# A change to a kernel

A Trainium2 kernel in Tile. Each change is traced through the code before it is run; then its result is given, and at the end why.

## The inputs

From the reference program:

~~~python
D_MODEL = 1024
BATCH = 1
SEQ = 256
DEPTH = 2
PLE_DIM = 256
N_BRANCHES = 3
POOL_WINDOWS = (2, 4, 8, 16)
POOL_GROUPS = 4
POOL_WIDTH = D_MODEL
POOL_GROUP_DIM = POOL_WIDTH // POOL_GROUPS
ATTN_GROUPS = ((128, 1), (512, 4), (2048, 16))
ATTN_HEADS_PER_GROUP = 4
ATTN_HEADS = ATTN_HEADS_PER_GROUP * len(ATTN_GROUPS)
ATTN_HEAD_DIM = 128
ATTN_WIDTH = ATTN_HEADS * ATTN_HEAD_DIM
ATTN_OUT_WIDTH = ATTN_HEADS_PER_GROUP * ATTN_HEAD_DIM
ALIBI_MAX_BIAS = 8.0
NEG_INF = -1e30
HGRN_HEADS = 8
HGRN_HEAD_DIM = 128
HGRN_WIDTH = HGRN_HEADS * HGRN_HEAD_DIM
HGRN_CHUNK = 32
FFN_HIDDEN = ((8 * D_MODEL + 3 * 256 - 1) // (3 * 256)) * 256
IN_SIZES = (POOL_WIDTH, ATTN_WIDTH, ATTN_WIDTH, ATTN_WIDTH,
            HGRN_WIDTH, HGRN_WIDTH, HGRN_WIDTH, HGRN_WIDTH, HGRN_WIDTH,
            N_BRANCHES * D_MODEL)
IN_WIDTH = sum(IN_SIZES)
DEEPNORM_ALPHA = (2 * DEPTH) ** 0.25
DEEPNORM_BETA = (8 * DEPTH) ** -0.25
LN_EPS = 1e-5
RMS_EPS = 1e-6
def setup_inputs(seed: int = 0) -> dict:
    key = jax.random.key(seed)
    ks = jax.random.split(key, 20)
    f32 = jnp.float32
    def dense(k, shape, fan_in, scale=1.0):
        return jax.random.normal(k, shape, f32) * (scale * fan_in ** -0.5)
    def gain(k, shape):
        return 1.0 + 0.02 * jax.random.normal(k, shape, f32)
    def small(k, shape):
        return 0.02 * jax.random.normal(k, shape, f32)
    return {
        "x": jax.random.normal(ks[0], (BATCH, SEQ, D_MODEL), f32),
        "p": jax.random.normal(ks[1], (DEPTH, BATCH, SEQ, PLE_DIM), f32),
        "w_in": dense(ks[2], (DEPTH, D_MODEL, IN_WIDTH), D_MODEL),
        "pool_w": dense(ks[3], (DEPTH, POOL_GROUPS, POOL_GROUP_DIM, POOL_GROUP_DIM), POOL_GROUP_DIM),
        "pool_scale": gain(ks[4], (DEPTH, POOL_WIDTH)),
        "w_branch_a": dense(ks[5], (DEPTH, POOL_WIDTH, D_MODEL), POOL_WIDTH),
        "w_branch_b": dense(ks[6], (DEPTH, ATTN_OUT_WIDTH, D_MODEL), ATTN_OUT_WIDTH),
        "w_branch_c": dense(ks[7], (DEPTH, HGRN_WIDTH, D_MODEL), HGRN_WIDTH),
        "hgrn_lb_logits": 0.5 * jax.random.normal(ks[8], (DEPTH, 2 * HGRN_WIDTH), f32),
        "hgrn_norm_w": gain(ks[9], (DEPTH, HGRN_WIDTH)),
        "w_out": dense(ks[10], (DEPTH, D_MODEL, D_MODEL), D_MODEL, DEEPNORM_BETA),
        "ln1_g": gain(ks[11], (DEPTH, D_MODEL)),
        "ln1_b": small(ks[12], (DEPTH, D_MODEL)),
        "w_ffn_gate": dense(ks[13], (DEPTH, D_MODEL, FFN_HIDDEN), D_MODEL),
        "w_ffn_up": dense(ks[14], (DEPTH, D_MODEL, FFN_HIDDEN), D_MODEL),
        "w_ffn_down": dense(ks[15], (DEPTH, FFN_HIDDEN, D_MODEL), FFN_HIDDEN, DEEPNORM_BETA),
        "w_ple_proj": dense(ks[16], (DEPTH, PLE_DIM, D_MODEL), PLE_DIM, DEEPNORM_BETA),
        "w_ple_gate": dense(ks[17], (DEPTH, D_MODEL, D_MODEL), D_MODEL),
        "ln2_g": gain(ks[18], (DEPTH, D_MODEL)),
        "ln2_b": small(ks[19], (DEPTH, D_MODEL)),
    }
def setup_inputs(seed=0):
    import zlib
    import numpy as np
    out = dict(_drawn_inputs(seed))
    spreads = {}
    factors = {'pool_scale': 8.0, 'hgrn_lb_logits': 8.0, 'hgrn_norm_w': 8.0}
    for name, (base, spread) in spreads.items():
        noise = np.random.default_rng([zlib.crc32(name.encode()), seed]).standard_normal(out[name].shape)
        drawn = base * np.exp(spread * noise) if base else spread * noise
        out[name] = __import__('jax').numpy.asarray(drawn.astype(out[name].dtype))
    for name, factor in factors.items():
        out[name] = (out[name] * factor).astype(out[name].dtype)
    return out
~~~

## The kernel

This version passes the check below. Parts that the changes do not touch are left out, as marked.

~~~python
from contextlib import ExitStack
import concourse.bass as bass
import concourse.tile as tile
from concourse import mybir
from concourse.masks import make_identity
from concourse._compat import with_exitstack
F32 = mybir.dt.float32
F32R = mybir.dt.float32r
I32 = mybir.dt.int32
AF = mybir.ActivationFunctionType
ALU = mybir.AluOpType
AX = mybir.AxisListType
P = 128
D = 1024
S = 256
KD = D // P
DEPTH = 2
ALPHA = (2 * DEPTH) ** 0.25
LN_EPS = 1e-5
RMS_EPS = 1e-6
FFN = 2816
NF = FFN // P
HEADS = 12
DH_SCALE = 128.0 ** -0.5
C_A, C_QA, C_KA, C_VA, C_QH, C_IH, C_FF, C_FB, C_GH, C_GATE = (
    0, 1024, 2560, 4096, 5632, 6656, 7680, 8704, 9728, 10752)
K_DIST = 0
K_MASK = K_DIST + 1024
K_TRIF = K_MASK + 544
K_TRIB = K_TRIF + 64
K_EDGE = K_TRIB + 64
K_END = K_EDGE + 4 * 16
def slope(h):
    return 2.0 ** (-8.0 * (h + 1) / HEADS)
# ... lines 35 to 63 left out
            c[:, K_EDGE + 16 * g + 8 + i] = w / (S - t + h)
    return c
@with_exitstack
def trunk(ctx: ExitStack, tc: tile.TileContext, x, p, w_in, pool_w, pool_scale, w_branch_a,
          w_branch_b, w_branch_c, hgrn_lb_logits, hgrn_norm_w, w_out, ln1_g, ln1_b, w_ffn_gate,
          w_ffn_up, w_ffn_down, w_ple_proj, w_ple_gate, ln2_g, ln2_b, consts, out):
    nc = tc.nc
    V, A, PE, G = nc.vector, nc.scalar, nc.tensor, nc.gpsimd
    ctx.enter_context(tc.manual_schedule(engines={
        mybir.EngineType.Activation, mybir.EngineType.DVE, mybir.EngineType.PE}))
    cst = ctx.enter_context(tc.tile_pool(name="cst", bufs=1))
    sl = ctx.enter_context(tc.tile_pool(name="sl", bufs=1))
    wp = ctx.enter_context(tc.tile_pool(name="wp", bufs=3))
    tp = ctx.enter_context(tc.tile_pool(name="tp", bufs=1))
    sm = ctx.enter_context(tc.tile_pool(name="sm", bufs=4))
    psg = ctx.enter_context(tc.tile_pool(name="psg", bufs=4, space=bass.MemoryType.PSUM))
    pst = ctx.enter_context(tc.tile_pool(name="pst", bufs=4, space=bass.MemoryType.PSUM))
    def slot(tag, shape, dt=F32):
        return sl.tile(shape, dt, tag=tag, name=tag)
    def work(shape, dt=F32):
        return tp.tile(shape, dt, tag="w", bufs=7, name="w")
    def misc(shape, dt=F32):
        return tp.tile(shape, dt, tag="m", bufs=4, name="m")
    def half2k(shape, dt=F32):
        return tp.tile(shape, dt, tag="h", bufs=10, name="h")
    def small(shape, tag):
        return sm.tile(shape, F32, tag=tag, name=tag)
    def gbank():
        return psg.tile([P, 512], F32, tag="g", name="g")
    def tbank():
        return pst.tile([P, 512], F32, tag="t", name="t")
    def f(ap):
        return ap.bitcast(F32)
    ident = cst.tile([P, P], F32, name="ident")
    make_identity(nc, ident)
    xt = slot("x", [P, 2, D])
    def load_x(t, hf):
        cs = slice(512 * hf, 512 * hf + 512)
        nc.sync.dma_start(out=xt[:, t, cs], in_=x[0, t * P:(t + 1) * P, cs])
    chunks = []
    def cols(w, c0):
        chunks.append((w[:, c0:c0 + 256].rearrange("(k p) c -> p k c", p=P), 8))
    def blk(w, r0, c0):
        chunks.append((w[r0:r0 + 512, c0:c0 + 512].rearrange("(k p) c -> p k c", p=P), 4))
    def rws(w, r0):
        chunks.append((w[r0:r0 + 256, :].rearrange("(k p) c -> p k c", p=P), 2))
    for l in range(DEPTH):
        def both(*c0s):
            for c0 in c0s:
                blk(w_in[l], 0, c0)
                blk(w_in[l], 512, c0)
# ... lines 115 to 130 left out
        for n in range(2):
            for k in range(2):
                blk(w_in[l], 512 * k, C_GATE + 1024 + 512 * n)
            blk(w_branch_b[l], 0, 512 * n)
        chunks.append((pool_w[l].rearrange("g (k p) c -> p (g k) c", p=P), 8))
        for n in range(2):
            for k in range(2):
# ... lines 138 to 151 left out
    NCH = len(chunks)
    raw, split = {}, {}
    pos = {"dma": 0, "split": 0, "use": 0}
    def dma_begin():
        i = pos["dma"]
        src, k = chunks[i]
        t = wp.tile([P, k, 2048 // k], F32, tag="raw", name="raw")
        raw[i] = t
        pos["dma"] += 1
        return k, lambda ks: nc.sync.dma_start(out=t[:, ks, :], in_=src[:, ks, :])
    def dma_chunk():
        if pos["dma"] < NCH:
            k, load = dma_begin()
            load(slice(0, k))
    def split_begin():
        i = pos["split"]
        k = chunks[i][1]
        t = raw.pop(i)
        hi = wp.tile([P, k, 2048 // k], F32R, tag="whi", name="whi")
        lo = wp.tile([P, k, 2048 // k], F32R, tag="wlo", name="wlo")
        split[i] = (hi, lo)
        pos["split"] += 1
        def hi_part(ks):
            A.activation(out=hi[:, ks, :], in_=t[:, ks, :], func=AF.Copy)
        def lo_part(ks):
            V.tensor_tensor(out=lo[:, ks, :], in0=t[:, ks, :], in1=f(hi[:, ks, :]), op=ALU.subtract)
            if ks.stop == k:
                dma_chunk()
        return k, hi_part, lo_part
    late = []
    def flush():
        if late:
            late.pop()()
    def split_chunk():
        flush()
        if pos["split"] < NCH:
            late.append(split_later())
    def split_later():
        k, hi_part, lo_part = split_begin()
        hi_part(slice(0, k))
        return lambda: lo_part(slice(0, k))
    def use_chunk():
        if pos["use"] == pos["split"] - 1:
            flush()
        i = pos["use"]
        pos["use"] += 1
        return split.pop(i)
    log = []
    tasks = []
    busy = []
    asleep = set()
    gated = set()
    credit = [0]
    live = [0]
    held = [0]
    scored = [0]
    def resume(t):
        try:
            c = next(t[1])
        except StopIteration:
            tasks.remove(t)
            return None
        if c is None:
            asleep.add(id(t))
        return c
    def amid(width=4):
        for t in tasks[:width]:
            if id(t) in asleep:
                asleep.discard(id(t))
                resume(t)
    def background(budget=3000, width=4):
        turn = 0
        credit[0] = min(credit[0] + budget, max(budget, 3000))
        while credit[0] > 0:
            act = [t for t in tasks[:width] if id(t) not in asleep]
            if not act:
                return
            t = act[turn % len(act)]
            turn += 1
            credit[0] -= resume(t) or 0
    def room(n):
        c = 0
        while held[0] + n > 10:
            amid()
            background(1000)
            c += 1
            assert c < 1000
        held[0] += n
        if c:
            log.append((pos["use"], "room", c))
    def banks_for(n):
        while live[0] + n > 4:
            yield None
        live[0] += n
    def free(n):
        live[0] -= n
    def finish(kind):
        n = 0
        while any(t[0] == kind for t in tasks):
            amid(8)
            background(10 ** 9, 8)
            n += 1
            assert n < 1000
        if n:
            log.append((pos["use"], kind, n))
    pend = []
    def step_end(then=None, budget=3000, banks=1, need=0):
        background(budget)
        if then is not None:
            pend.append((then, banks, need))
        while pend:
            fn, _, n = pend[0]
            if held[0] + n > 10 and sum(e[1] for e in pend) <= 2:
                break
            pend.pop(0)
            if n:
                room(n)
            fn()
        split_chunk()
    def mm3(ps, a, b, first, last):
        (ah, al), (bh, bl) = a, b
        PE.matmul(ps, lhsT=ah, rhs=bh, start=first, stop=False)
        PE.matmul(ps, lhsT=ah, rhs=bl, start=False, stop=False)
        PE.matmul(ps, lhsT=al, rhs=bh, start=False, stop=last)
    def gemm_cols(w, act, ps, nk=8, m0=0, nm=2):
        for m in range(nm):
            if m == 1:
                amid()
            for k in range(nk):
                ms = slice((m0 + m) * P, (m0 + m + 1) * P)
                mm3(ps[:, m * S:(m + 1) * S], (w[0][:, k, ms], w[1][:, k, ms]),
                    act(k), k == 0, k == nk - 1)
    def gemm_wide(w, ps):
        for m in range(2):
            ms = slice(m * P, (m + 1) * P)
            for k in range(KD):
                wide = (ps[m], w[0][:, k, ms], xx[:, k].rearrange("p a t -> p (a t)"))
                narrow = (ps[m][:, 0:S], w[1][:, k, ms], xx[:, k, 0, :])
                for i, (o, a, b) in enumerate((wide, narrow) if k == 0 else (narrow, wide)):
                    PE.matmul(o, lhsT=a, rhs=b, start=k == 0 and i == 0, stop=k == KD - 1 and i == 1,
                              skip_group_check=True)
    def joined(ps, dst):
        for m in range(2):
            A.activation(out=dst[:, m, :], in_=ps[m][:, 0:S], func=AF.Copy)
            V.tensor_tensor(out=dst[:, m, :], in0=dst[:, m, :], in1=ps[m][:, S:2 * S], op=ALU.add)
    def xk(k):
        return xh[:, k, :], xl[:, k, :]
    def xtok(k, t):
        return xh[:, k, t * P:(t + 1) * P], xl[:, k, t * P:(t + 1) * P]
    def xperm(k, t):
        return xh[:, k, t:S:2], xl[:, k, t:S:2]
    def tok_part(ps, w, i, n, act, t, passes=(0, 1, 2), ks=range(4)):
        if len(passes) == 3:
            order = [(k, p) for k in ks for p in passes]
        else:
            order = [(k, p) for p in passes for k in ks]
        for k, p in order:
            (ah, al), wh, wl = act(4 * i + k, t), w[0][:, k, :], w[1][:, k, :]
            a, b = ((ah, wh), (al, wh), (ah, wl))[p]
            PE.matmul(ps, lhsT=a, rhs=b, start=i == 0 and k == 0 and p == 0,
                      stop=i == n - 1 and k == 3 and p == 2)
    def tok_block(act, evac, n=2):
        ps = [gbank(), gbank()]
        for i in range(n):
            w = use_chunk()
            for t in range(2):
                tok_part(ps[t], w, i, n, act, t)
                if t == 0:
                    amid()
            step_end((lambda: [evac(t, ps[t]) for t in range(2)]) if i == n - 1 else None, banks=2)
    def split_to(hi, lo, src, scale=None):
        if scale is None:
            A.activation(out=hi, in_=src, func=AF.Copy)
            V.tensor_tensor(out=lo, in0=src, in1=f(hi), op=ALU.subtract)
        else:
            A.activation(out=hi, in_=src, func=AF.Copy, scale=scale)
            V.scalar_tensor_tensor(out=lo, in0=src, scalar=scale, in1=f(hi), op0=ALU.mult, op1=ALU.subtract)
    def newton(out, y, v, n):
        t = small([P, n], "rs_t")
        V.tensor_tensor(out=t, in0=y, in1=y, op=ALU.mult)
        V.tensor_tensor(out=t, in0=t, in1=v, op=ALU.mult)
        V.tensor_scalar(out=t, in0=t, scalar1=-0.5, scalar2=1.5, op0=ALU.mult, op1=ALU.add)
        V.tensor_tensor(out=out, in0=t, in1=y, op=ALU.mult)
    def rsqrt(out, v, n):
        y = small([P, n], "rs_y")
        G.tensor_tensor(out=y, in0=v, in1=mhalf.to_broadcast([P, n]) if n > 1 else mhalf, op=ALU.pow)
        newton(out, y, v, n)
    def turn_x(t, hf):
        ps = tbank()
        for k in range(4):
            PE.transpose(ps[:, k * P:(k + 1) * P], xt[:, t, (4 * hf + k) * P:(4 * hf + k + 1) * P], ident)
        return ps
    def split_x(t, hf, ps, hi=True, lo=True):
        v = ps.rearrange("p (k t) -> p k t", t=P)
        ks, ts_ = slice(4 * hf, 4 * hf + 4), slice(t * P, (t + 1) * P)
        if hi:
            A.activation(out=xh[:, ks, ts_], in_=v, func=AF.Copy)
        if lo:
            V.tensor_tensor(out=xl[:, ks, ts_], in0=v, in1=f(xh[:, ks, ts_]), op=ALU.subtract)
    def transpose_x(t, hf):
        split_x(t, hf, turn_x(t, hf))
    class Norm:
        def __init__(self, t, gb, scale):
            self.t, self.gb, self.scale = t, gb, scale
            self.st = small([P, 2, 6], "ln_st")
        def add(self, hf, ps):
            dst = xt[:, self.t, 512 * hf:512 * hf + 512]
            if self.scale is None:
                V.tensor_tensor(out=dst, in0=dst, in1=ps, op=ALU.add)
            else:
                V.scalar_tensor_tensor(out=dst, in0=dst, scalar=self.scale, in1=ps, op0=ALU.mult, op1=ALU.add)
            V.bn_stats(out=self.st[:, hf, :], in_=dst)
        def rest(self, then=None):
# ... lines 365 to 370 left out
            G.tensor_tensor(out=y, in0=ve, in1=mhalf, op=ALU.pow)
            cs = [slice(512 * hf, 512 * hf + 512) for hf in range(2)]
            for c in cs:
                V.scalar_tensor_tensor(out=xt[:, t, c], in0=xt[:, t, c], scalar=mv[:, 0:1], in1=gb[:, 0, c],
                                       op0=ALU.subtract, op1=ALU.mult)
            r = small([P, 1], "ln_r")
            newton(r, y, ve, 1)
            for hf, c in enumerate(cs):
                V.scalar_tensor_tensor(out=xt[:, t, c], in0=xt[:, t, c], scalar=r, in1=gb[:, 1, c],
                                       op0=ALU.mult, op1=ALU.add)
                if then is not None:
                    then(t, hf)
    def load_gb(tag, g, b):
        t = slot(tag, [P, 2, D])
        nc.scalar.dma_start(out=t[:, 0, :], in_=g[None, :].to_broadcast([P, D]))
        nc.scalar.dma_start(out=t[:, 1, :], in_=b[None, :].to_broadcast([P, D]))
        return t
    def hgrn_task(l, hp, q, ff, kf, fb, kb, vt, gt, oh, ol):
        F, B = attF, attB
        while busy:
            yield None
        busy.append(hp)
        dg, across = None, []
        smask = kc[:, K_MASK:K_MASK + 512]
        emask = kc[:, K_MASK + 1:K_MASK + 513]
        def c32(a):
            return a.rearrange("p (h b c u) -> p (h b) c u", h=2, c=2, u=32)
        def c4(a):
            return a.rearrange("p (h b c u) -> p h b c u", h=2, c=2, u=32)
        for d in range(2):
            fwd = d == 0
            e, la = (0, 1) if fwd else (1, 0)
            ft, kt = (ff, kf) if fwd else (fb, kb)
            f0 = ft[:, 1:513]
            Ct, Rt = work([P, 512]), work([P, 512])
            if fwd:
                V.tensor_tensor_scan(out=Ct, data0=smask, data1=f0, initial=0.0, op0=ALU.max, op1=ALU.mult)
                yield 1200
                V.tensor_tensor_scan(out=Rt[:, ::-1], data0=ft[:, 2:514][:, ::-1], data1=emask[:, ::-1],
                                     initial=0.0, op0=ALU.mult, op1=ALU.max)
            else:
                V.tensor_tensor_scan(out=Ct[:, ::-1], data0=emask[:, ::-1], data1=f0[:, ::-1],
                                     initial=0.0, op0=ALU.max, op1=ALU.mult)
                yield 1200
# ... lines 415 to 417 left out
            QI, KI = work([P, 512]), work([P, 512])
            C, R, q3, k3, q2, k2 = c32(Ct), c32(Rt), c32(q), c32(kt), c32(QI), c32(KI)
            V.reciprocal(out=q2[:, :, e, :], in_=R[:, :, e, :])
            yield 1730
# ... lines 422 to 432 left out
            QL = work([P, 2, 5, 64])
            KL = None
            qb = range(1, 4) if fwd else range(0, 3)
            kb_ = range(0, 3) if fwd else range(1, 4)
            for L, blks, src, intra, own, far, fac in (
                    (QL, qb, q, QI, e, la, Ct), (KL, kb_, kt, KI, la, e, Rt)):
                if L is None:
                    L = KL = work([P, 2, 5, 64])
                b0 = blks[0]
                dst = L[:, :, 0:5:2, :].rearrange("p h b (c u) -> p h b c u", u=32)
                def v(a):
                    return c4(a)[:, :, b0:b0 + 3]
                V.tensor_tensor(out=dst[:, :, :, own, :], in0=v(src)[:, :, :, own, :],
                                in1=v(fac)[:, :, :, own, :], op=ALU.mult)
                V.tensor_tensor(out=dst[:, :, :, far, :], in0=v(intra)[:, :, :, far, :],
                                in1=tot[:, :, b0:b0 + 3, own, :].to_broadcast([P, 2, 3, 32]), op=ALU.mult)
                yield 600
            t64 = small([P, 2, 4, 1], "t64")
            V.tensor_tensor(out=t64, in0=tot[:, :, :, 0, :], in1=tot[:, :, :, 1, :], op=ALU.mult)
            for L, lo_side, sc in ((QL, not fwd, 2 if fwd else 1), (KL, fwd, 1 if fwd else 2)):
                s_pos, d_pos = (0, 1) if lo_side else (4, 3)
                V.tensor_tensor(out=L[:, :, d_pos, :], in0=L[:, :, s_pos, :],
                                in1=t64[:, :, sc, :].to_broadcast([P, 2, 64]), op=ALU.mult)
            held[0] -= 5 * d
            yield 650
            yield None
            if dg is None:
                yield from banks_for(1)
                dg = tbank()
            else:
                yield from banks_for(2)
            for h in range(2):
                for b in range(4):
                    cs = slice(h * S + 64 * b, h * S + 64 * b + 64)
                    po, co = 64 * (b % 2), d * S + (2 * h + b // 2) * 64
                    PE.matmul(dg[po:po + 64, co:co + 64], lhsT=KI[:, cs], rhs=QI[:, cs], start=True, stop=True)
            across.append((QL, KL))
            if d == 0:
                continue
            cr, lg = tbank(), tbank()
            for h in range(2):
                for t in range(2):
                    co = (2 * h + t) * 64
                    for po, (Q, K) in zip((0, 64), across):
                        PE.matmul(cr[po:po + 64, co:co + 64], lhsT=K[:, h, 4 * t, :], rhs=Q[:, h, 4 * t, :],
                                  start=True, stop=True)
            for h in range(2):
                for e, (Q, K) in enumerate(across):
                    qp = Q[:, h, 2:4, :] if e == 0 else Q[:, h, 1:3, :]
                    kp = K[:, h, 1:3, :] if e == 0 else K[:, h, 2:4, :]
                    co = (2 * h + e) * P
                    PE.matmul(lg[:, co:co + P], lhsT=kp.rearrange("p b u -> p (b u)"),
                              rhs=qp.rearrange("p b u -> p (b u)"), start=True, stop=True)
            if d == 1:
                busy.clear()
        for d, t, k in ((0, F, K_TRIF), (1, B, K_TRIB)):
            V.copy_predicated(out=t, mask=kc[:, k:k + 64].bitcast(I32)[:, None, :].to_broadcast([P, 4, 64]),
                              data=dg[:, d * S:(d + 1) * S].rearrange("p (g c) -> p g c", c=64))
            yield 330
        at = misc([P, 4, P])
        al = misc([P, 4, P])
        for hf in range(2):
            r = slice(64 * hf, 64 * hf + 64)
            A.activation(out=at[r, :, 64 * (1 - hf):64 * (1 - hf) + 64],
                         in_=cr[r, 0:256].rearrange("p (g c) -> p g c", c=64), func=AF.Copy)
            V.tensor_tensor(out=at[r, :, 64 * hf:64 * hf + 64], in0=F[r], in1=B[r], op=ALU.add)
        A.activation(out=al, in_=lg.rearrange("p (g c) -> p g c", c=P), func=AF.Copy)
        free(3)
        yield 850
        yield None
        while l not in gated:
            yield None
        yield from banks_for(1)
        po = tbank()
        for t in range(2):
            for h in range(2):
                hs = slice((2 * hp + h) * P, (2 * hp + h + 1) * P)
                o = po[:, (2 * t + h) * P:(2 * t + h + 1) * P]
                PE.matmul(o, lhsT=at[:, 2 * h + t, :], rhs=vt[:, t, hs], start=True, stop=False)
                PE.matmul(o, lhsT=al[:, 2 * h + 1 - t, :], rhs=vt[:, 1 - t, hs], start=False, stop=True)
        ms = small([P, 4], "ms")
        sq = misc([P, 512])
        for i in range(4):
            A.activation(out=sq[:, i * P:(i + 1) * P], in_=po[:, i * P:(i + 1) * P], func=AF.Square,
                         accum_out=ms[:, i:i + 1])
        V.tensor_scalar(out=ms, in0=ms, scalar1=1.0 / P, scalar2=RMS_EPS, op0=ALU.mult, op1=ALU.add)
        r = small([P, 4], "rms")
        y = small([P, 4], "rs_y")
        G.tensor_tensor(out=y, in0=ms, in1=mhalf.to_broadcast([P, 4]), op=ALU.pow)
        yield 300
        newton(r, y, ms, 4)
        yield 600
        for t in range(2):
            for h in range(2):
                hs = slice((2 * hp + h) * P, (2 * hp + h + 1) * P)
                i = 2 * t + h
                V.scalar_tensor_tensor(out=gt[:, t, hs], in0=po[:, i * P:(i + 1) * P], scalar=r[:, i:i + 1],
                                       in1=gt[:, t, hs], op0=ALU.mult, op1=ALU.mult)
            yield 800
        free(1)
        yield None
        yield from banks_for(1)
        pt = tbank()
        for h in range(2):
            hs = slice((2 * hp + h) * P, (2 * hp + h + 1) * P)
            for t in range(2):
                PE.transpose(pt[:, h * S + t * P:h * S + (t + 1) * P], gt[:, t, hs], ident)
        for h in range(2):
            k = 2 * hp + h
            nw = vec[:, 16 + 8 * l + k:17 + 8 * l + k]
            split_to(oh[:, k, :], ol[:, k, :], pt[:, h * S:(h + 1) * S], nw)
            if h == 1:
                free(1)
            yield 400
    def attn_task(j, qs, ks, va, vb, ob):
        hh = j % 2
        sj = slope(j)
        js = slice(j * P, (j + 1) * P)
        yield None
        yield from banks_for(2)
        pss = []
        for t in range(2):
            ts_ = slice(hh * S + t * P, hh * S + (t + 1) * P)
            ps = tbank()
            PE.matmul(ps[:, 0:256], lhsT=qs[0][:, ts_], rhs=ks[0][:, hh * S:(hh + 1) * S], start=True, stop=True)
            PE.matmul(ps[:, 256:384], lhsT=qs[1][:, ts_], rhs=ks[1][:, ts_], start=True, stop=True)
            PE.matmul(ps[:, 384:512], lhsT=qs[2][:, ts_], rhs=ks[2][:, ts_], start=True, stop=True)
            pss.append(ps)
        scored[0] += 1
        if scored[0] % 2 == 0:
            held[0] -= 6
        parts = []
        for t, ps in enumerate(pss):
            sc = misc([P, 512])
            mx = small([P, 1], "mx")
            V.tensor_tensor_reduce(out=sc, in0=ps, in1=kc[:, K_DIST + 512 * t:K_DIST + 512 * t + 512],
                                   scale=sj, scalar=-3.0e38, op0=ALU.subtract, op1=ALU.max, accum_out=mx)
            nm = small([P, 1], "nm")
            V.tensor_scalar(out=nm, in0=mx, scalar1=-1.0, scalar2=None, op0=ALU.mult)
            den = small([P, 1], "den")
            A.activation(out=sc, in_=sc, func=AF.Exp, bias=nm, accum_out=den)
            free(1)
            parts.append((sc, den))
            yield 900
        for sc, den in parts:
            rd = small([P, 1], "rd")
            V.reciprocal(out=rd, in_=den)
            V.tensor_scalar(out=sc, in0=sc, scalar1=rd, scalar2=None, op0=ALU.mult)
            yield 500
        pts = []
        for sc, den in parts:
            yield None
            yield from banks_for(1)
            pp = tbank()
            for i in range(4):
                PE.transpose(pp[:, i * P:(i + 1) * P], sc[:, i * P:(i + 1) * P], ident)
            pt = misc([P, 512])
            A.activation(out=pt, in_=pp, func=AF.Copy)
            free(1)
            pts.append(pt)
        yield None
        yield from banks_for(1)
        po = tbank()
        for t, pt in enumerate(pts):
            o = po[:, t * P:(t + 1) * P]
            PE.matmul(o, lhsT=va[:, 0, js], rhs=pt[:, 0:P], start=True, stop=False)
            PE.matmul(o, lhsT=va[:, 1, js], rhs=pt[:, P:2 * P], start=False, stop=False)
            PE.matmul(o, lhsT=va[:, t, 512 + j * P:512 + (j + 1) * P], rhs=pt[:, 2 * P:3 * P], start=False, stop=False)
            PE.matmul(o, lhsT=vb[:, t, js], rhs=pt[:, 3 * P:4 * P], start=False, stop=True)
        src = po[:, 0:S].rearrange("p (r i) -> p r i", r=2)
        def nat(a):
            return a.rearrange("p (i r) -> p r i", r=2)
        split_to(nat(ob[:, 0, j, :]), nat(ob[:, 1, j, :]), src)
        free(1)
        yield 400
    def pool_task(l, g, a, mix):
        while busy or scored[0] < 4 * l + 4:
            yield None
        busy.append(g)
        w = 2 << g
        h = w // 2
        cur = a
        lo = 0
        n = 272
        for s in range(g + 1):
            nxt = work([P, 2, 272])
            sh = 1 if s == 0 else 1 << (s - 1)
            l2 = lo + sh
            r2 = n if s == 0 else n - sh
            right = 0 if s == 0 else sh
            V.tensor_tensor(out=nxt[:, :, l2:r2], in0=cur[:, :, l2 - sh:r2 - sh],
# ... lines 624 to 635 left out
        yield 850
        while held[0] + 2 > 10:
            yield None
        held[0] += 2
# ... lines 640 to 647 left out
    _, load0 = dma_begin()
# ... lines 649 to 654 left out
    _, load1 = dma_begin()
# ... lines 656 to 660 left out
    kc = cst.tile([P, K_END], F32, name="kc")
    vec = cst.tile([P, 64], F32, name="vec")
    lb = cst.tile([P, 16], F32, name="lb")
    omlb = cst.tile([P, 16], F32, name="omlb")
    mhalf = cst.tile([P, 1], F32, name="mhalf")
    attF = cst.tile([P, 4, 64], F32, name="attF")
    attB = cst.tile([P, 4, 64], F32, name="attB")
    def load_constants():
        nc.sync.dma_start(out=kc, in_=consts)
        rows = tp.tile([64, P], F32, tag="h", bufs=10, name="rows")
        for i, src in enumerate((pool_scale, hgrn_norm_w)):
            nc.sync.dma_start(out=rows[16 * i:16 * i + 16, :], in_=src.rearrange("l (k p) -> (l k) p", p=P))
        nc.sync.dma_start(out=rows[32:64, :], in_=hgrn_lb_logits.rearrange("l (k p) -> (l k) p", p=P))
        psc = tbank()
        PE.transpose(psc[:, 0:64], rows, ident[0:64, 0:64])
        V.tensor_copy(out=vec, in_=psc[:, 0:64])
        lbm = cst.tile([P, 16], F32, name="lbm")
        lbe = cst.tile([P, 2, 16], F32, name="lbe")
        lbd = cst.tile([P, 16], F32, name="lbd")
        V.memset(mhalf, -0.5)
        V.tensor_tensor(out=lbm, in0=vec[:, 32:48], in1=vec[:, 48:64], op=ALU.max)
        for l in range(2):
            V.tensor_tensor(out=lbe[:, l, :], in0=vec[:, 32 + 16 * l:48 + 16 * l], in1=lbm, op=ALU.subtract)
        A.activation(out=lbe, in_=lbe, func=AF.Exp)
        V.tensor_tensor(out=lbd, in0=lbe[:, 0, :], in1=lbe[:, 1, :], op=ALU.add)
        V.reciprocal(out=lbd, in_=lbd)
# ... lines 687 to 693 left out
    for l in range(DEPTH):
        vt = slot("s4", [P, 2, D])
        gt = slot("s5", [P, 2, D])
        def ev(hf, t, ps):
            A.activation(out=vt[:, t, 512 * hf:512 * hf + 512], in_=ps, func=AF.Copy)
        if l == 0:
            still = work([P, 512])
            V.memset(still, 0.0)
            def spin(n):
                for _ in range(n):
                    PE.matmul(idle[:, 0:S], lhsT=still[:, 0:P], rhs=still[:, 0:S], start=True, stop=True)
            idle = tbank()
            spin(3)
            ps = [gbank(), gbank()]
# ... lines 708 to 711 left out
            def piece(k):
                hi_part(slice(k, k + 1))
                lo_part(slice(k, k + 1))
# ... lines 715 to 743 left out
        else:
            ws = [use_chunk() for _ in range(3)]
            ps = [[gbank(), gbank()] for _ in range(2)]
            def go(t, hf, i, passes=(0, 1, 2)):
                tok_part(ps[t][hf], ws[2 * hf + i], i, 2, xtok, t, passes)
# ... lines 749 to 767 left out
            split_chunk()
            ws.append(use_chunk())
            for t in range(2):
                go(t, 1, 1)
# ... lines 772 to 776 left out
        for hp in range(4):
# ... lines 778 to 780 left out
            def ev_q(ps=ps_q, five=five):
                q = half2k([P, 512])
                A.activation(out=q, in_=ps, func=AF.Sigmoid)
                V.tensor_tensor(out=q, in0=q, in1=ps, op=ALU.mult)
                five.append(q)
            step_end(ev_q, need=1)
            for d in range(2):
                ps = gbank()
                gemm_cols(use_chunk(), xk, ps)
                def ev_f(ps=ps, d=d, hp=hp, five=five):
                    ft, kt = half2k([P, 514]), half2k([P, 512])
                    A.activation(out=ft[:, 1:513], in_=ps, func=AF.Sigmoid)
                    V.tensor_scalar(out=ft[:, 0:514:513], in0=ft[:, 1:513:511], scalar1=1.0, scalar2=1.0,
                                    op0=ALU.max, op1=ALU.min)
                    A.activation(out=kt, in_=ps, func=AF.Sigmoid, scale=-1.0)
                    if l > 0:
                        for h in range(2):
# ... lines 798 to 803 left out
                    if d == 1:
                        tasks.append(("hgrn", hgrn_task(l, hp, *five, vt, gt, oh, ol)))
                step_end(ev_f, need=2)
            if hp == 0:
                for hf in range(2):
                    def ev(t, ps, hf=hf):
                        s = misc([P, 512])
                        A.activation(out=s, in_=ps, func=AF.Sigmoid)
                        V.tensor_tensor(out=gt[:, t, 512 * hf:512 * hf + 512], in0=ps, in1=s, op=ALU.mult)
                        if hf == 1 and t == 1:
                            gated.add(l)
                    tok_block(xtok, ev)
            for g in {1: (0, 1), 3: (2,)}.get(hp, ()):
                def ev(t, ps, g=g):
                    dst = va[:, t, 512 * g:512 * g + 512] if g < 2 else vb[:, t, :]
                    A.activation(out=dst, in_=ps, func=AF.Copy)
                tok_block(xperm, ev)
        ob = slot("s8", [P, 2, 4, S], F32R)
        for jp in range(2):
            qk = []
            for i in range(6):
                ps = gbank()
                gemm_cols(use_chunk(), xk, ps)
                def ev_qk(ps=ps, jp=jp, i=i, qk=qk):
                    t = half2k([P, 512])
                    for h in range(2):
                        A.activation(out=t[:, h * S:(h + 1) * S].rearrange("p (r i) -> p r i", r=2),
                                     in_=ps[:, h * S:(h + 1) * S].rearrange("p (i r) -> p r i", r=2),
                                     func=AF.Copy, scale=DH_SCALE / slope(2 * jp + h) if i < 3 else 1.0)
                    qk.append(t)
                    if i == 5:
                        for h in range(2):
                            tasks.append((f"attn{jp}", attn_task(2 * jp + h, qk[0:3], qk[3:6], va, vb, ob)))
                step_end(ev_qk, 3300, need=1)
        mix = {}
        for g in range(4):
            ps = gbank()
            gemm_cols(use_chunk(), xk, ps)
            def ev_a(ps=ps, g=g):
                a = half2k([P, 2, 272])
                A.activation(out=a[:, :, 8:264], in_=ps.rearrange("p (m t) -> p m t", t=S), func=AF.Copy)
                for c0 in (0, 264):
                    V.tensor_scalar(out=a[:, :, c0:c0 + 8], in0=a[:, :, 8:16], scalar1=0.0, scalar2=0.0,
                                    op0=ALU.max, op1=ALU.min)
                tasks.append(("pool", pool_task(l, g, a, mix)))
            step_end(ev_a, need=1)
        finish("hgrn")
        mg = slot("s4", [P, 2, D])
        def gate(ps, s):
            A.activation(out=s, in_=ps, func=AF.Tanh, scale=0.5)
            return s
        def branch(n, gates, act, first=False, pieces=2, then=None):
            def ev_gate(t, ps):
                gate(ps, gates[:, t, :])
            def ev(t, ps):
                s, dst = gates[:, t, :], mg[:, t, 512 * n:512 * n + 512]
                if first:
                    V.scalar_tensor_tensor(out=dst, in0=s, scalar=1.0, in1=ps, op0=ALU.add, op1=ALU.mult)
                else:
                    V.scalar_tensor_tensor(out=s, in0=s, scalar=1.0, in1=ps, op0=ALU.add, op1=ALU.mult)
                    V.tensor_tensor(out=dst, in0=dst, in1=s, op=ALU.add)
            tok_block(xtok, ev_gate)
            tok_block(act, ev, n=pieces)
        def tok_of(hi, lo):
            return lambda k, t: (hi(k)[:, t * P:(t + 1) * P], lo(k)[:, t * P:(t + 1) * P])
        for n in range(2):
            branch(n, slot("s5", [P, 2, 512]), tok_of(lambda k: oh[:, k, :], lambda k: ol[:, k, :]), first=True)
        finish("attn1")
        for n in range(2):
# ... lines 873 to 878 left out
        for g in range(4):
            ps = tbank()
            mh, ml = mix[g]
            for m in range(2):
# ... lines 883 to 893 left out
        def turn(n):
            for j in (2 * n, 2 * n + 1):
                ps = tbank()
                for k in range(2):
                    for t in range(2):
                        c0 = (2 * j + k) * P
                        PE.transpose(ps[:, k * S + t * P:k * S + (t + 1) * P], mg[:, t, c0:c0 + P], ident)
                ks = slice(2 * j, 2 * j + 2)
                v = ps.rearrange("p (k t) -> p k t", t=S)
                A.activation(out=mh[:, ks, :], in_=v, func=AF.Copy, scale=0.5)
                V.scalar_tensor_tensor(out=ml[:, ks, :], in0=v, scalar=0.5, in1=f(mh[:, ks, :]),
                                       op0=ALU.mult, op1=ALU.subtract)
        def turn_later(n):
            yield None
            turn(n)
            yield 1300
        for n in range(2):
            branch(n, slot("s8", [P, 2, 512]), tok_of(lambda k: ph[:, k, :], lambda k: pl_[:, k, :]))
            if n == 0:
                tasks.append(("turn", turn_later(0)))
        tpp = slot("s8", [P, 2, 2, S], F32R)
        tph, tpl = tpp[:, 0], tpp[:, 1]
        ps = tbank()
        for k in range(2):
            for t in range(2):
                PE.transpose(ps[:, k * S + t * P:k * S + (t + 1) * P], pT[:, t, k * P:(k + 1) * P], ident)
        split_to(tph.rearrange("p k t -> p (k t)"), tpl.rearrange("p k t -> p (k t)"), ps)
        gb = load_gb("s5", ln1_g[l], ln1_b[l])
        def rows_gemm(n, act, norms, between=None):
            banks = [[gbank(), gbank()], [gbank(), gbank()]]
            def part(i, w, t, hf, ks=(0, 1)):
                cs = slice(512 * hf, 512 * hf + 512)
                for k in ks:
                    mm3(banks[t][hf], act(2 * i + k, t), (w[0][:, k, cs], w[1][:, k, cs]),
                        i == 0 and k == 0, i == n - 1 and k == 1)
            for i in range(n - 2):
                w = use_chunk()
                for t in range(2):
                    for hf in range(2):
                        part(i, w, t, hf)
                if i == 0 and between is not None:
                    between()
                step_end()
# ... lines 937 to 945 left out
        class Handover:
# ... lines 947 to 959 left out
            def finish(self):
                self.ps = [turn_x(1, hf) for hf in range(2)]
                for hf in range(2):
                    split_x(1, hf, self.ps[hf], lo=False)
            def finish_lo(self):
                for hf in range(2):
                    split_x(1, hf, self.ps[hf], hi=False)
        finish("turn")
        norms = [Norm(t, gb, ALPHA) for t in range(2)]
# ... lines 969 to 972 left out
        for t in range(2):
            for hf in range(2):
                ps = gbank()
                cs = slice(512 * hf, 512 * hf + 512)
                for k in range(2):
                    tk = slice(t * P, (t + 1) * P)
                    mm3(ps, (tph[:, k, tk], tpl[:, k, tk]), (w[0][:, k, cs], w[1][:, k, cs]), k == 0, k == 1)
                A.activation(out=pl2[:, t, cs], in_=ps, func=AF.Copy, scale=0.5)
        def ev(hf, t, ps):
            cs = slice(512 * hf, 512 * hf + 512)
            s = gate(ps, misc([P, 512]))
            V.scalar_tensor_tensor(out=s, in0=s, scalar=1.0, in1=pl2[:, t, cs], op0=ALU.add, op1=ALU.mult)
            V.scalar_tensor_tensor(out=xt[:, t, cs], in0=xt[:, t, cs], scalar=ALPHA, in1=s,
                                   op0=ALU.mult, op1=ALU.add)
        ws = [use_chunk(), use_chunk()]
        ps = [gbank(), gbank()]
        def go(t, i, passes=(0, 1, 2)):
            tok_part(ps[t], ws[i], i, 2, xtok, t, passes)
# ... lines 991 to 1007 left out
        hs = [slot(tag, [P, 2, 4, S], F32R) for tag in ("sa", "sb", "s4", "s5", "s8")]
        hs.append(slot("s7", [P, 2, 2, S], F32R))
        for c in range(NF // 2):
            pg, pu = [gbank(), gbank()], [tbank(), tbank()]
            gemm_wide(use_chunk(), pg)
            s, u = misc([P, 2, S]), misc([P, 2, S])
            def ev_g():
                joined(pg, s)
                A.activation(out=s, in_=s, func=AF.Silu)
            def ev_u():
                joined(pu, u)
                V.tensor_tensor(out=s, in0=s, in1=u, op=ALU.mult)
                i = 2 * (c % 2)
                split_to(hs[c // 2][:, 0, i:i + 2, :], hs[c // 2][:, 1, i:i + 2, :], s)
# ... lines 1022 to 1028 left out
        def store(t, hf):
            cs = slice(512 * hf, 512 * hf + 512)
            nc.sync.dma_start(out=out[0, t * P:(t + 1) * P, cs], in_=xt[:, t, cs])
        def hact(k, t):
            a = hs[k // 4]
            tk = slice(t * P, (t + 1) * P)
            return a[:, 0, k % 4, tk], a[:, 1, k % 4, tk]
        norms = [Norm(t, gb, None) for t in range(2)]
        if not last:
            norm1 = Handover(norms, *rows_gemm(NF // 2, hact, norms))
        else:
# ... lines 1040 to 1046 left out
_INS = ['x', 'p', 'w_in', 'pool_w', 'pool_scale', 'w_branch_a', 'w_branch_b', 'w_branch_c',
        'hgrn_lb_logits', 'hgrn_norm_w', 'w_out', 'ln1_g', 'ln1_b', 'w_ffn_gate', 'w_ffn_up',
        'w_ffn_down', 'w_ple_proj', 'w_ple_gate', 'ln2_g', 'ln2_b']
_OUTS = [((1, S, D), 'float32')]
def kernel(**inputs):
    import numpy as _np
    import concourse.bacc as _bacc
    import concourse.tile as _tile
    from concourse import mybir as _mybir
    from concourse.bass_utils import run_bass_kernel_spmd as _run
    nc = _bacc.Bacc("TRN2", target_bir_lowering=False, num_devices=1)
    arrays, args = {}, []
    given = {name: inputs[name] for name in _INS}
    given["consts"] = constants()
    for name, a in given.items():
        a = _np.ascontiguousarray(a)
        arrays[f"in_{name}_dram"] = a
        args.append(nc.dram_tensor(f"in_{name}_dram", a.shape, _mybir.dt.from_np(a.dtype), kind="ExternalInput").ap())
    for i, (shape, dtype) in enumerate(_OUTS):
        dt = _mybir.dt.from_np(_np.dtype(dtype))
        args.append(nc.dram_tensor(f"out_{i}_dram", shape, dt, kind="ExternalOutput").ap())
    with _tile.TileContext(nc) as tc:
        trunk(tc, *args)
    r = _run(nc, [arrays], core_ids=[0])
    got = tuple(r.results[0][f"out_{i}_dram"] for i in range(len(_OUTS)))
    return got[0]
~~~

## The check

Each version is built for the chip and then run in the instruction-level simulator with its race detector on. The run must end, and the outputs must be finite and agree with the reference within bounds. A version can fail by a data race, a semaphore race, a deadlock, NaN or inf, wrong values, a read of memory that it has not written, or a refusal by the build. The simulator fills memory that was never written with NaN and refuses most reads of bytes that still belong to an earlier tile. Tile gives a tile its slot at its first write; tiles of one tag take their slots in the order in which the code first writes them, while other ready work may be reordered; a deadlock over slots is found when the kernel is built.

## Change 1, to the kernel above

~~~diff
--- before.py
+++ after.py
@@ -82,8 +82,17 @@
         return sl.tile(shape, dt, tag=tag, name=tag)
     def work(shape, dt=F32):
         return tp.tile(shape, dt, tag="w", bufs=7, name="w")
-    def misc(shape, dt=F32):
+    ring = []
+    def misc(shape, dt=F32, done=True):
+        ring.append(done)
         return tp.tile(shape, dt, tag="m", bufs=4, name="m")
+    def pair():
+        while not all(ring[-4:-2]):
+            yield None
+        ring.extend((False, False))
+        return len(ring) - 2, [tp.tile([P, 512], F32, tag="m", bufs=4, name="m") for _ in range(2)]
+    def unpair(i):
+        ring[i] = ring[i + 1] = True
     def half2k(shape, dt=F32):
         return tp.tile(shape, dt, tag="h", bufs=10, name="h")
     def small(shape, tag):
@@ -200,6 +209,7 @@
     tasks = []
     busy = []
     asleep = set()
+    queued = []
     gated = set()
     credit = [0]
     live = [0]
@@ -215,6 +225,8 @@
             asleep.add(id(t))
         return c
     def amid(width=4):
+        while queued and live[0] < 4:
+            queued.pop(0)()
         for t in tasks[:width]:
             if id(t) in asleep:
                 asleep.discard(id(t))
@@ -390,7 +402,7 @@
         while busy:
             yield None
         busy.append(hp)
-        dg, across = None, []
+        dgs, across = [], []
         smask = kc[:, K_MASK:K_MASK + 512]
         emask = kc[:, K_MASK + 1:K_MASK + 513]
         def c32(a):
@@ -455,17 +467,25 @@
                                 in1=t64[:, :, sc, :].to_broadcast([P, 2, 64]), op=ALU.mult)
             held[0] -= 5 * d
             yield 650
-            yield None
-            if dg is None:
-                yield from banks_for(1)
-                dg = tbank()
+            def diagonal(d=d, KI=KI, QI=QI):
+                if d == 0:
+                    live[0] += 1
+                    dgs.append(tbank())
+                for h in range(2):
+                    for b in range(4):
+                        cs = slice(h * S + 64 * b, h * S + 64 * b + 64)
+                        po, co = 64 * (b % 2), d * S + (2 * h + b // 2) * 64
+                        PE.matmul(dgs[0][po:po + 64, co:co + 64], lhsT=KI[:, cs], rhs=QI[:, cs],
+                                  start=True, stop=True)
+            if d == 0:
+                queued.append(diagonal)
             else:
+                yield None
+                while not dgs:
+                    yield None
                 yield from banks_for(2)
-            for h in range(2):
-                for b in range(4):
-                    cs = slice(h * S + 64 * b, h * S + 64 * b + 64)
-                    po, co = 64 * (b % 2), d * S + (2 * h + b // 2) * 64
-                    PE.matmul(dg[po:po + 64, co:co + 64], lhsT=KI[:, cs], rhs=QI[:, cs], start=True, stop=True)
+                at_ring, both_ = yield from pair()
+                diagonal()
             across.append((QL, KL))
             if d == 0:
                 continue
@@ -485,12 +505,12 @@
                               rhs=qp.rearrange("p b u -> p (b u)"), start=True, stop=True)
             if d == 1:
                 busy.clear()
+        dg = dgs[0]
         for d, t, k in ((0, F, K_TRIF), (1, B, K_TRIB)):
             V.copy_predicated(out=t, mask=kc[:, k:k + 64].bitcast(I32)[:, None, :].to_broadcast([P, 4, 64]),
                               data=dg[:, d * S:(d + 1) * S].rearrange("p (g c) -> p g c", c=64))
             yield 330
-        at = misc([P, 4, P])
-        al = misc([P, 4, P])
+        at, al = (a.rearrange("p (g c) -> p g c", c=P) for a in both_)
         for hf in range(2):
             r = slice(64 * hf, 64 * hf + 64)
             A.activation(out=at[r, :, 64 * (1 - hf):64 * (1 - hf) + 64],
@@ -510,10 +530,10 @@
                 o = po[:, (2 * t + h) * P:(2 * t + h + 1) * P]
                 PE.matmul(o, lhsT=at[:, 2 * h + t, :], rhs=vt[:, t, hs], start=True, stop=False)
                 PE.matmul(o, lhsT=al[:, 2 * h + 1 - t, :], rhs=vt[:, 1 - t, hs], start=False, stop=True)
+        unpair(at_ring)
         ms = small([P, 4], "ms")
-        sq = misc([P, 512])
         for i in range(4):
-            A.activation(out=sq[:, i * P:(i + 1) * P], in_=po[:, i * P:(i + 1) * P], func=AF.Square,
+            A.activation(out=al[:, i, :], in_=po[:, i * P:(i + 1) * P], func=AF.Square,
                          accum_out=ms[:, i:i + 1])
         V.tensor_scalar(out=ms, in0=ms, scalar1=1.0 / P, scalar2=RMS_EPS, op0=ALU.mult, op1=ALU.add)
         r = small([P, 4], "rms")
@@ -549,6 +569,7 @@
         sj = slope(j)
         js = slice(j * P, (j + 1) * P)
         yield None
+        sc_ring, scs = yield from pair()
         yield from banks_for(2)
         pss = []
         for t in range(2):
@@ -563,7 +584,7 @@
             held[0] -= 6
         parts = []
         for t, ps in enumerate(pss):
-            sc = misc([P, 512])
+            sc = scs[t]
             mx = small([P, 1], "mx")
             V.tensor_tensor_reduce(out=sc, in0=ps, in1=kc[:, K_DIST + 512 * t:K_DIST + 512 * t + 512],
                                    scale=sj, scalar=-3.0e38, op0=ALU.subtract, op1=ALU.max, accum_out=mx)
@@ -586,10 +607,9 @@
             pp = tbank()
             for i in range(4):
                 PE.transpose(pp[:, i * P:(i + 1) * P], sc[:, i * P:(i + 1) * P], ident)
-            pt = misc([P, 512])
-            A.activation(out=pt, in_=pp, func=AF.Copy)
+            A.activation(out=sc, in_=pp, func=AF.Copy)
             free(1)
-            pts.append(pt)
+            pts.append(sc)
         yield None
         yield from banks_for(1)
         po = tbank()
@@ -599,6 +619,7 @@
             PE.matmul(o, lhsT=va[:, 1, js], rhs=pt[:, P:2 * P], start=False, stop=False)
             PE.matmul(o, lhsT=va[:, t, 512 + j * P:512 + (j + 1) * P], rhs=pt[:, 2 * P:3 * P], start=False, stop=False)
             PE.matmul(o, lhsT=vb[:, t, js], rhs=pt[:, 3 * P:4 * P], start=False, stop=True)
+        unpair(sc_ring)
         src = po[:, 0:S].rearrange("p (r i) -> p r i", r=2)
         def nat(a):
             return a.rearrange("p (i r) -> p r i", r=2)
~~~

### Trace

1. The diff, hunk by hunk.
   - `misc` records a flag in `ring`. New `pair()`/`unpair()` make two `[P, 512]` tiles of tag "m" (4 slots, 2048 bytes per partition each).
   - `queued` holds deferred closures, and `amid` runs them while `live[0] < 4`.
   - hgrn: the d = 0 diagonal matmuls become a queued closure on a tbank. For d = 1 the task waits for `dgs`, two banks and a pair, then runs the closure.
   - hgrn: `at` and `al` become views of the pair. `sq` goes, and Square writes into `al`.
   - attn: `sc` comes from a pair taken before the banks. The transposed probabilities overwrite `sc` instead of a new `pt`.

2. Shapes and views. The old `at` was `[P, 4, P]`, and the new one is `a.rearrange("p (g c) -> p g c", c=P)` of 512 columns: the same bytes. The generator expression unpacks two items. All of `at` is written before the po matmuls: for rows 0 to 63, columns 64:128 by the Activation copy and 0:64 by the add, and the mirror image for rows 64 to 127. `al` is filled by one copy of `lg`. Nothing unwritten is read.

3. Square into `al[:, i, :]`: does it destroy data still needed? The last readers of `al` are the po matmuls `lhsT=al[:, 2 * h + 1 - t, :]`, emitted before. This is a write after a read on one tile, which Tile orders. Input is PSUM, output is 128 fp32 in SBUF, legal on ScalarE. `unpair(at_ring)` stands before the Squares, but no yield lies between, so no other task can emit a write in that gap.

4. `A.activation(out=sc, in_=pp)` in attn. The four transposes that read `sc` come earlier, so Tile makes the copy wait for them. `den` and `rd` have been consumed by then. `parts` has two different tiles, so the second tile's scores survive the first overwrite. `unpair(sc_ring)` follows the last matmul that reads `pt`. Closed.

5. The ring test. `all(ring[-4:-2])`: with an empty ring the slice is empty and the first pair passes. Ring [F F] gives an empty slice, so a second pair passes: 4 slots. Ring [F F F F] blocks a third until the older pair is done. At most two pairs hold tag "m" when no plain `misc` intervenes.

6. Can a plain `misc` arrive with four slots held? Printed callers are the gate `ev` at `hp == 0`, the PLE `ev` and the FFN. The last two come after `finish("hgrn")` and `finish("attn1")`. At hp 0 only one hgrn task exists, so at most two slots are held. Its pair is needed after both directions. Printed yields of one direction (1200, 1730, 600, 600, 650) come to 4780 with more left out, so two are at least 9560; the gate's four steps give about 12000. Even if the pair comes early, two slots stay free for `s`, which is written and read inside the same `ev`.

7. First-write order. An hgrn pair is entered in `ring` before an attn pair, but its first write comes after the two `yield 330`, so the attn pair may write first. Does the ring then misname the slots? Slots come from a free pool, and at most four tiles are unfinished whenever a pair is granted, so a finished tile's slot exists for each new one. Closed on that count.

8. The queued diagonal and tag "w", 7 slots. Unfinished d = 0 tiles: QI, KI, QL, KL. Direction 1 adds Ct, Rt, QI: seven. KI of direction 1 is the eighth, and would need the diagonal's reads of the old QI and KI to finish. If Vector blocked there while PE, ahead of the diagonal, needed a later Vector result, the result would be a cycle. How far does the task get before the next `amid`? `background` caps credit at 3000 (3300 for the qk steps). After the push come the 1200 scan, the second scan (its yield is in the left-out lines 415 to 417), then the 1730 reciprocal into QI. With only the printed costs 1200 + 1730 = 2930, close to the whole cap, so KI is at the edge; any ordinary scan cost for Rt puts it past the cap. The next gemm calls `amid` at m == 1 and emits the diagonal.

9. Could `live[0] < 4` fail at that `amid`? It requires four banks held, such as two attn tasks with two each, or hgrn's three plus another. These free after 900 or 850 of background. An overlap with the end of hgrn 3's first direction is conceivable. By the printed budget, 25 steps or so separate hgrn 0's start from the attn tasks, which puts hgrn 3 late in its work. Not excluded, but nothing printed shows it.

10. Hold and wait. hgrn takes two banks (live 3 with `dg`) and then waits for a pair; attn takes a pair and then waits for two banks. A cycle needs the pair that hgrn waits for to be in an attn task without banks. An attn task tries its banks in the resume that grants its pair, so it lacks them only if live is 3 or more already. If hgrn 3 holds three while `ring` ends in [hgrn 2, attn 0], hgrn 2 needs just one bank (live 4, allowed), then unpairs. `amid` goes in list order, so hgrn 3 resumes before attn 1 and gets the pair. If attn 0 and attn 1 hold the pairs and attn 0 has scored, it later needs one bank and finishes. attn 2 arrives six 3300-budget steps later. Closed for these schedules.

11. The closure itself. `d=d, KI=KI, QI=QI` are bound by default, so later rebinding does no harm. `while not dgs` guarantees that the bank exists before d = 1. `live[0] += 1` is returned by `free(3)` with `cr` and `lg`. The two directions write disjoint columns, `d * S` on, with complete one-matmul groups. On PSUM start flags the Trainium skill says that they clear written bits and not data, so d = 0 results survive.

12. `queued.append` without `yield None` leaves `across` unaffected: QL and KL of direction 0 remain live to the cr and lg matmuls, as counted in step 8. KL of direction 1 reuses the slot of Ct, whose last read is QL's product on Vector, already emitted.

13. Weighing. No data fault is found; Tile tracks all the new in-place writes. The remaining risk is a build deadlock over tag "w" or over pair and bank waits, both dependent on left-out costs. The riskiest access is the late read of KI and QI in `diagonal`, closed by `queued.pop(0)()` at the head of `amid` together with the credit cap. The forecast is a pass, with deadlock as the alternative.

Verdict before the run: it passes the check (chance of passing: 71 in 100).

### Result

The version passed the check.

## Why change 1 passed

A near version deadlocked:

~~~text
DeadlockException: Deadlock detected!
Tile m_2741 (needed by I-2743, InstCustomDveAnt from kernel.py::579) is waiting for a slot of tag 'm' (without tag= or offset=, a tile's tag is its name) of pool 'tp' (bufs=4); all of that tag's slots are held by m_2649, m_2656, m_2724, m_2731.
Tile raw_2815 (needed by I-2816, InstDMACopy from kernel.py::161) is waiting for a slot of tag 'raw' (without tag= or offset=, a tile's tag is its name) of pool 'wp' (bufs=3); all of that tag's slots are held by raw_2538, raw_2607, raw_2689.
[cut]
~~~

From that version to this one:

~~~diff
--- before.py
+++ after.py
@@ -83,6 +83,15 @@
     def work(shape, dt=F32):
         return tp.tile(shape, dt, tag="w", bufs=7, name="w")
-    def misc(shape, dt=F32):
+    ring = []
+    def misc(shape, dt=F32, done=True):
+        ring.append(done)
         return tp.tile(shape, dt, tag="m", bufs=4, name="m")
+    def pair():
+        while not all(ring[-4:-2]):
+            yield None
+        ring.extend((False, False))
+        return len(ring) - 2, [tp.tile([P, 512], F32, tag="m", bufs=4, name="m") for _ in range(2)]
+    def unpair(i):
+        ring[i] = ring[i + 1] = True
     def half2k(shape, dt=F32):
         return tp.tile(shape, dt, tag="h", bufs=10, name="h")
@@ -476,4 +485,5 @@
                     yield None
                 yield from banks_for(2)
+                at_ring, both_ = yield from pair()
                 diagonal()
             across.append((QL, KL))
@@ -501,6 +511,5 @@
                               data=dg[:, d * S:(d + 1) * S].rearrange("p (g c) -> p g c", c=64))
             yield 330
-        at = misc([P, 4, P])
-        al = misc([P, 4, P])
+        at, al = (a.rearrange("p (g c) -> p g c", c=P) for a in both_)
         for hf in range(2):
             r = slice(64 * hf, 64 * hf + 64)
@@ -522,8 +531,8 @@
                 PE.matmul(o, lhsT=at[:, 2 * h + t, :], rhs=vt[:, t, hs], start=True, stop=False)
                 PE.matmul(o, lhsT=al[:, 2 * h + 1 - t, :], rhs=vt[:, 1 - t, hs], start=False, stop=True)
+        unpair(at_ring)
         ms = small([P, 4], "ms")
-        sq = misc([P, 512])
         for i in range(4):
-            A.activation(out=sq[:, i * P:(i + 1) * P], in_=po[:, i * P:(i + 1) * P], func=AF.Square,
+            A.activation(out=al[:, i, :], in_=po[:, i * P:(i + 1) * P], func=AF.Square,
                          accum_out=ms[:, i:i + 1])
         V.tensor_scalar(out=ms, in0=ms, scalar1=1.0 / P, scalar2=RMS_EPS, op0=ALU.mult, op1=ALU.add)
@@ -561,4 +570,5 @@
         js = slice(j * P, (j + 1) * P)
         yield None
+        sc_ring, scs = yield from pair()
         yield from banks_for(2)
         pss = []
@@ -575,5 +585,5 @@
         parts = []
         for t, ps in enumerate(pss):
-            sc = misc([P, 512])
+            sc = scs[t]
             mx = small([P, 1], "mx")
             V.tensor_tensor_reduce(out=sc, in0=ps, in1=kc[:, K_DIST + 512 * t:K_DIST + 512 * t + 512],
@@ -598,8 +608,7 @@
             for i in range(4):
                 PE.transpose(pp[:, i * P:(i + 1) * P], sc[:, i * P:(i + 1) * P], ident)
-            pt = misc([P, 512])
-            A.activation(out=pt, in_=pp, func=AF.Copy)
+            A.activation(out=sc, in_=pp, func=AF.Copy)
             free(1)
-            pts.append(pt)
+            pts.append(sc)
         yield None
         yield from banks_for(1)
@@ -611,4 +620,5 @@
             PE.matmul(o, lhsT=va[:, t, 512 + j * P:512 + (j + 1) * P], rhs=pt[:, 2 * P:3 * P], start=False, stop=False)
             PE.matmul(o, lhsT=vb[:, t, js], rhs=pt[:, 3 * P:4 * P], start=False, stop=True)
+        unpair(sc_ring)
         src = po[:, 0:S].rearrange("p (r i) -> p r i", r=2)
         def nat(a):
~~~

The place most easily broken is tag "m", four slots shared by the hgrn and attn tasks and the inline `misc` callers. In the near version one attn task asks for up to four: two `sc`, then two `pt`; hgrn adds `at`, `al`, `sq`, with no slot count at emission.

The message shows the result: m_2741, wanted by I-2743, finds all four slots held. I-2743, from line 579, is the `tensor_tensor_reduce` that first writes `sc`: the hunk that starts at the near version's line 575 counts to it, and the `mx` tile fits the id between. Which tasks own the four holders is not named. With engine order fixed by `manual_schedule`, a first write that waits for a slot also stops its engine's later instructions. The raw_2815 wait is likely the consequence: raw tiles are released by the `lo_part` subtracts on Vector, queued behind.

Here `while not all(ring[-4:-2])` delays emission until the pair before the newest is done. `A.activation(out=sc, in_=pp, func=AF.Copy)` and Square into `al` remove the further requests, so a started task needs only its own two tiles. `unpair` comes after the last matmuls have been emitted, so a later claimant stands behind them. The slot rule is Tile's, as the check states it; the wait is the message's.

On a chip. No chip run of this version is shown, and a pass in the simulator leaves that open.

The trace in hindsight. The forecast was right. Steps 5 and 10 decided it: two pairs fill four slots, and the pair and bank waits resolve on the schedules traced.

Step 8 is false in "`background` caps credit at 3000 (3300 for the qk steps)": `finish` calls `background(10 ** 9, 8)`, so a diagonal queued there would not meet `amid` before KI. Step 13 repeats that credit cap as the closing line; it does not cover `finish`. The 16 qk and pool steps before `finish("hgrn")` make that unlikely.

Step 9 is false in "two attn tasks with two each" and in its 850. An attn task frees its first bank before the `yield 900` of the resume that took both, so it holds at most one of its two score banks when the next `amid` starts. hgrn runs `free(3)` after the two `yield 330`, before `yield 850`. Both errors overstate how long banks are held, so the conclusion stands.

Steps 8 and 12 also rest on left-out lines: the second scan's cost, and whether `tot` keeps Ct alive. The pass settles the open doubts of steps 8 to 10 for this build's schedule. The near version's diff leaves the queued diagonal unchanged, so its deadlock does not test it.

To carry over. When tasks emitted in turns share one tag's slots under a fixed engine order, check that each reserves all its tiles before its first write and that they are released in emission only after the last readers; test scheduling budgets at every caller, `finish` included.
